# A change to a kernel

A Trainium2 kernel in raw Bass for eight cores. Each change is traced through the code before it is run; then its result is given, and at the end why.

## The inputs

From the reference program:

~~~python
D_MODEL = 2048
BATCH = 2
SEQ = 8192
DEPTH = 1
CHUNK = 64
D_MIX = D_MODEL
CONV_WIDTH = D_MIX // 2
CONV_HEADS = 8
CONV_HEAD_DIM = CONV_WIDTH // CONV_HEADS
CONV_K = 3
POOL_WIDTH = D_MIX - CONV_WIDTH
POOL_WINDOWS = (2, 4, 8, 16)
N_POOL_GROUPS = len(POOL_WINDOWS)
POOL_GROUP_DIM = POOL_WIDTH // N_POOL_GROUPS
IN_PROJ_WIDTH = 3 * CONV_WIDTH + POOL_WIDTH
D_FF = ((8 * D_MODEL // 3 + 255) // 256) * 256
EPS = 1e-6
kernel_name = "hybrid_shortconv_multiscale_pool_block"
def setup_inputs(seed: int = 0) -> dict:
    key = jax.random.key(seed)
    ks = jax.random.split(key, 16)
    L = DEPTH
    def nrm(k, shape, fan_in):
        return jax.random.normal(k, shape, jnp.float32) * (fan_in ** -0.5)
    def gain(k, shape):
        return 1.0 + 0.05 * jax.random.normal(k, shape, jnp.float32)
    return {
        "x": jax.random.normal(ks[0], (BATCH, SEQ, D_MODEL), jnp.float32),
        "ln_mix_pre": gain(ks[1], (L, D_MODEL)),
        "w_in": nrm(ks[2], (L, D_MODEL, IN_PROJ_WIDTH), D_MODEL),
        "conv_w": nrm(ks[3], (L, CONV_K, CONV_WIDTH), CONV_K),
        "pool_w": nrm(ks[4], (L, N_POOL_GROUPS, POOL_GROUP_DIM, POOL_GROUP_DIM), POOL_GROUP_DIM),
        "pool_scale": gain(ks[5], (L, POOL_WIDTH)),
        "w_out": nrm(ks[6], (L, D_MIX, D_MODEL), D_MIX),
        "ln_mix_post": gain(ks[7], (L, D_MODEL)),
        "ln_ffn_pre": gain(ks[8], (L, D_MODEL)),
        "w_gate": nrm(ks[9], (L, D_MODEL, D_FF), D_MODEL),
        "w_up": nrm(ks[10], (L, D_MODEL, D_FF), D_MODEL),
        "w_down": nrm(ks[11], (L, D_FF, D_MODEL), D_FF),
        "ln_ffn_post": gain(ks[12], (L, D_MODEL)),
    }
~~~

## The kernel

This version passes the check below. Parts that the changes do not touch are left out, as marked.

~~~python
import numpy as np
import concourse.bass as bass
import concourse.mybir as mybir
from concourse.bass_utils import run_bass_kernel_spmd
from contextlib import ExitStack
F32 = mybir.dt.float32
BF16 = mybir.dt.bfloat16
AF = mybir.ActivationFunctionType
ALU = mybir.AluOpType
N_CORES = 8
D = 2048
KC = 16
TT = 512
NTILE = 4
TOK = 2048
HALO = 16
DFF = 5632
FC = 44
EPS = 1e-6
NCONST = 160
C_G0, C_G1, C_G2, C_G3, C_CONV, C_PSC, C_INV = 0, 16, 32, 48, 64, 88, 96
STD_P = 3
class Count:
    def __init__(self, sem):
        self.sem, self.n, self.value = sem, 0, {}
    def tick(self, *events):
        self.n += 1
        for ev in events:
            self.value[ev] = self.n
        return 1
    def landed(self, *events):
        self.n += 16
        for ev in events:
            self.value[ev] = self.n
        return 16
    def at(self, *event):
        return self.value[event] if PASS["real"] else 1
    def has(self, *event):
        return event in self.value
PASS = {"real": False}
class Nothing:
    def then_inc(self, sem, n):
        return self
class Queue:
    def __init__(self, engine):
        self.engine, self.past = engine, {}
    def wait_ge(self, sem, value):
        if self.engine is None or self.past.get(sem.name, 0) >= value:
            return
        self.past[sem.name] = value
        self.engine.wait_ge(sem, value)
    def matmul(self, out, **kw):
        return self.engine.matmul(out, **kw) if self.engine is not None else Nothing()
    def activation(self, **kw):
        return self.engine.activation(**kw) if self.engine is not None else Nothing()
    def tensor_tensor(self, **kw):
        return self.engine.tensor_tensor(**kw) if self.engine is not None else Nothing()
    def tensor_scalar(self, **kw):
        return self.engine.tensor_scalar(**kw) if self.engine is not None else Nothing()
    def scalar_tensor_tensor(self, **kw):
        return self.engine.scalar_tensor_tensor(**kw) if self.engine is not None else Nothing()
    def memset(self, ap, value):
        return self.engine.memset(ap, value) if self.engine is not None else Nothing()
    def dma_start(self, **kw):
        return self.engine.dma_start(**kw) if self.engine is not None else Nothing()
class Ring:
    def __init__(self, slots):
        self.slots, self.turn, self.of, self.before, self.holder = list(slots), 0, {}, {}, {}
        self.kept = set()
    def take(self, *key, lo=0, keep=False):
        for _ in range(len(self.slots) + 1):
            if self.turn < lo:
                self.turn = lo
            s = self.slots[self.turn]
            self.turn = (self.turn + 1) % len(self.slots)
            if s not in self.kept:
                break
        else:
            raise RuntimeError("no buffer is free")
        if keep:
            self.kept.add(s)
        self.of[key], self.before[key] = s, self.holder.get(s)
        self.holder[s] = key
        return s
    def give(self, *key):
        self.kept.discard(self.of[key])
    def restart(self):
        self.turn, self.holder, self.kept = 0, {}, set()
def std_plan():
    plan, ns, nx, ng = {}, 0, 0, 0
    for m in range(1, 8 * STD_P + 1):
        st, x1, xg, closed = [], [], [], False
        if m >= 2:
            while ns < KC and 8.6 + 1.45 * ns < 1.73 * m:
                st.append(ns)
                ns += 1
                closed = ns == KC
            while nx < min(KC, ns + 4):
                x1.append(nx)
                nx += 1
            if ns == KC:
                for _ in range(3):
                    if ng < KC:
                        xg.append(ng)
                        ng += 1
        plan[m] = (st, closed, x1, xg)
    assert ns == KC
    return plan, list(range(ng, KC))
STD_PLAN, STD_REST = std_plan()
N_ACC = 3
J0 = 2
SEQ = [(par, j) for par in (0, 1) for j in range(J0)] + [(par, j) for j in range(J0, 8) for par in (0, 1)]
TAIL_PAIRS = [6, 7, 5, 0, 1, 2, 3, 4]
STEP = {pj: s for s, pj in enumerate(SEQ)}
POOLED = [s for s in range(16) if SEQ[s][1] % 2 == 1]
YP_AT = {s: s + 2 if SEQ[s][1] >= J0 or SEQ[s][0] == 1 else s + 1 for s in POOLED}
YP = {n: [s for s in POOLED if YP_AT[s] == n] for n in range(18)}
PST = {n: [s for s in POOLED if YP_AT[s] + 1 == n] for n in range(18)}
GROUPS = [(kind, f) for f in range(STD_P, 22) for kind in ("g", "u")]
NG = len(GROUPS)
NEXT_AT = {n + 14 * t + 1: (t, 2 * n) for t in range(2) for n in range(8)}
CONV_OUT_AT = [3, 4, 5, 7, 8, 9, 11, 12]
N_CONV_GU = 24
STD_F = [list(range(STD_P)), list(range(STD_P - 1, -1, -1))]
HALVES = [[(f, e2) for f in STD_F[par] for e2 in range(2)] for par in range(2)]
def std_unit(p, par, f, z):
    return ("std", p, par if f == 0 else 0, f, z)
# ... lines 128 to 141 left out
    slot, before, before_sums, before_isums, turn, holder = {}, {}, [], [], [0, 1, 2, 3, 4], {}
    for st in stages:
# ... lines 144 to 152 left out
        if st[0] in ("std", "gu"):
# ... lines 154 to 159 left out
STAGES, SLOT, BEFORE, BEFORE_SUMS, BEFORE_ISUMS = unit_stages()
PLACE = {st: n for n, st in enumerate(STAGES)}
def build_program():
    nc = bass.Bass("TRN2", target_bir_lowering=False)
    xt = nc.dram_tensor("xt", [NTILE, 128, KC, TT], F32, kind="ExternalInput").ap()
    xhalo_d = nc.dram_tensor("xhalo_d", [128, KC, HALO], F32, kind="ExternalInput").ap()
    consts_d = nc.dram_tensor("consts", [128, NCONST], F32, kind="ExternalInput").ap()
    w_in_d = nc.dram_tensor("wst_in", [16, 128, 4096], F32, kind="ExternalInput").ap()
    pool_w_d = nc.dram_tensor("pool_w", [4, 256, 256], F32, kind="ExternalInput").ap()
    w_out_d = nc.dram_tensor("wst_out", [8, 128, 4096], F32, kind="ExternalInput").ap()
    w_gu_d = nc.dram_tensor("wst_gu", [44, 128, 4096], F32, kind="ExternalInput").ap()
    w_dn_d = nc.dram_tensor("wst_dn", [8, 128, 11264], F32, kind="ExternalInput").ap()
    yT = nc.dram_tensor("yT", [NTILE, 128, KC, TT], F32, kind="ExternalOutput").ap()
    wo_bf = nc.dram_tensor("wo_bf", [8, 128, 4096], BF16, kind="Internal").ap()
    wd_bf = nc.dram_tensor("wd_bf", [8, 128, 11264], BF16, kind="Internal").ap()
    rsd = nc.dram_tensor("rsd", [2, 128, TT], F32, kind="Internal").ap()
    pool_w_v = pool_w_d.rearrange("g (kc p) j -> p g kc j", p=128)
    with ExitStack() as es:
        def sb(name, shape, dt):
            return es.enter_context(nc.sbuf_tensor(name, shape, dt))
        def count(name):
            return Count(es.enter_context(nc.semaphore(name)))
        XG = sb("XG", [128, 56, TT], BF16)
        F0 = sb("F0", [128, FC, TT], BF16)
        F1 = sb("F1", [128, FC, TT], BF16)
        units = [sb(f"unit{i}", [128, 4096], BF16) for i in range(5)]
        Tt = [sb(f"tt{i}", [128, TT], F32) for i in range(10)]
# ... lines 187 to 194 left out
        banks = [es.enter_context(nc.psum_tensor(f"bank{i}", [128, TT], F32)) for i in range(8)]
        mm, ac, dv = count("mm_done"), count("act_done"), count("vec_done")
        unit_in = [count(f"unit_in{i}") for i in range(5)]
        x_in = [[count(f"x{w}_in{i}") for i in range(8)] for w in range(2)]
# ... lines 199 to 213 left out
        def ps(*key):
            return banks[bank_ring.of[key]]
        def sqv(*key):
            i = sq_ring.of.get(key, 0)
            return Tt[7 + i // 2][:].bitcast(BF16)[:, (i % 2) * TT:(i % 2 + 1) * TT]
        def sc(*key):
            return Tt[sc_ring.of.get(key, 4)]
        def gt(*key):
            return Tt[gt_ring.of.get(key, 0)]
        def cst(c):
            return consts[:, c:c + 1]
        def f32v(ap):
            return ap.bitcast(F32).rearrange("p a b -> p (a b)")
        def xg(par, k):
            return XG[:, 16 * par + k, :]
        def mixed(par, k):
            if par == 0:
                return XG[:, 32 + k, :]
            return XG[:, 48 + k, :] if k < 8 else F0[:, k - 8, :]
        def ffv(par, i):
            if par:
                lo = 2 * i if i < 4 else 2 * i + 4
                return f32v(F0[:, lo:lo + 2, :])
            if i < 12:
                return f32v(XG[:, 32 + 2 * i:34 + 2 * i, :])
            return f32v(XG[:, 2 * i:2 * i + 2, :])
        def ffv2(par, n):
            if par == 0:
                t, lo = XG, 32 + 4 * n if n < 6 else 4 * n
            else:
                t, lo = F0, 4 * n if n < 2 else 4 * n + 4
            return t[:, lo:lo + 4, :].bitcast(F32).rearrange("p (k a) b -> p k (a b)", a=2)
        def xs(k, where=0):
            return f32v(F0[:, 12 + 2 * k:14 + 2 * k, :]) if where == 0 else f32v(XG[:, 16 + 2 * k:18 + 2 * k, :])
        def xs2(n, where=0):
            t = F0[:, 12 + 4 * n:16 + 4 * n, :] if where == 0 else XG[:, 16 + 4 * n:20 + 4 * n, :]
            return t.bitcast(F32).rearrange("p (k a) b -> p k (a b)", a=2)
        def x1v(i):
            return f32v(XG[:, 2 * i:2 * i + 2, :])
        def x1v2(n):
            return XG[:, 4 * n:4 * n + 4, :].bitcast(F32).rearrange("p (k a) b -> p k (a b)", a=2)
        def nxb(i):
            return f32v((F0, F1)[i // 2][:, 40 + 2 * (i % 2):42 + 2 * (i % 2), :])
        def mov(i):
            return f32v(F1[:, 2 * i:2 * i + 2, :])
        def wide(i):
            return f32v(F1[:, 32 + 3 * i:35 + 3 * i, :])[:, 0:528]
        def vbuf(par, j):
            return f32v(F0[:, 24:27, :])[:, 0:528] if par == 1 and j >= J0 else wide(1)
        def PL(i):
            return F1[:, 12 + i, :]
        poolw = F0[:, 8:12, :].rearrange("p a b -> p (a b)").rearrange("p (g k n) -> p g k n", g=4, k=2)
        def ffa(par, f):
            return (F0, F1)[par][:, f, :]
        def unit(st):
            return units[SLOT[st]]
        def unit_at(st):
            return unit_in[SLOT[st]]
        def quad(st, n):
            return unit(st)[:, 1024 * n:1024 * n + 1024]
        def SQ(z, n):
            return units[4][:, (2 * z + n) * 1024:(2 * z + n + 1) * 1024]
        def XB(lo):
            return XG[:, lo:lo + 8, :]
        IT1, IT2, IT3 = F0[:, 36:44, :], F1[:, 20:28, :], F0[:, 28:36, :]
        def IT4(lo, hi):
            if hi <= 4:
                return F1[:, 28 + lo:28 + hi, :]
            t = Tt[lo // 2 - 2][:].bitcast(BF16).rearrange("p (k n) -> p k n", n=TT)
            return t[:, lo % 2:lo % 2 + hi - lo, :]
        def csq(i):
            t = Tt[(3, 6)[(i // 2) % 2]][:].bitcast(BF16)
            return t[:, (i % 2) * TT:(i % 2 + 1) * TT]
        def tensor_program(q):
            def bank(*key, keep=False):
                b = bank_ring.take(*key, keep=keep)
                old = bank_ring.before[key]
                if old is not None and ac.has("bank", *old):
                    q.wait_ge(ac.sem, ac.at("bank", *old))
                if old is not None and dv.has("bank", *old):
                    q.wait_ge(dv.sem, dv.at("bank", *old))
                return banks[b]
            def unit_ready(st):
                q.wait_ge(unit_at(st).sem, unit_at(st).at(*st))
            def ones_mm(out, rhs, first, end):
                return q.matmul(out, lhsT=ones[:], rhs=rhs, start=first, stop=end)
            def first_norm(t):
                b = bank("x_stat", t, keep=True)
                for kc in range(KC):
                    src = ac if kc % 2 == 0 else dv
                    q.wait_ge(src.sem, src.at("x_sq", t, kc))
                    ones_mm(b[:], sqv("x_sq", t, kc), kc == 0, kc == KC - 1).then_inc(
                        mm.sem, mm.tick(("x_stat", t, kc), ("sq", "x_sq", t, kc)))
                bank_ring.give("x_stat", t)
            def in_stage(p):
                def cols(s):
                    j = SEQ[s][1]
                    u0, u1 = ("in", p, j, 0), ("in", p, j, 1)
                    return (("C", u0, 0), ("u", u0, 1), ("v", u1, 0), ("B", u1, 1))
                def wv(st, k, col):
                    o = (2 * col + k // 8) * 1024 + (k % 8) * 128
                    return unit(st)[:, o:o + 128]
                def halos(s, keep=False):
                    b = bank("halo", s, keep=keep)
                    q.wait_ge(dv.sem, dv.at("xgh"))
                    for hi, (name, st, col) in enumerate(cols(s)[:3]):
                        unit_ready(st)
                        for k in range(KC):
                            i = q.matmul(b[:, 16 * hi:16 * hi + HALO], lhsT=wv(st, k, col), rhs=xgh[:, k, :],
                                         start=k == 0, stop=k == KC - 1)
                    i.then_inc(mm.sem, mm.tick(("halo", s)))
                def M(s, part):
                    par, j = SEQ[s]
                    if p == 0 and s == 0:
                        if part == 1:
                            return
                        bs = {c[0]: bank("in", p, s, c[0]) for c in cols(s)}
                        for two in (cols(s)[:2], cols(s)[2:]):
                            unit_ready(two[0][1])
                            for k in range(KC):
                                q.wait_ge(dv.sem, dv.at("xg", p, par, k))
                                for name, st, col in two:
                                    i = q.matmul(bs[name][:], lhsT=wv(st, k, col), rhs=xg(par, k), start=k == 0, stop=k == KC - 1)
                                    if k == KC - 1:
                                        i.then_inc(mm.sem, mm.tick(("in", p, s, name)))
                    else:
                        for name, st, col in cols(s)[2 * part:2 * part + 2]:
                            b = bank("in", p, s, name)
                            unit_ready(st)
                            for k in range(KC):
                                q.wait_ge(dv.sem, dv.at("xg", p, par, k))
                                i = q.matmul(b[:], lhsT=wv(st, k, col), rhs=xg(par, k), start=k == 0, stop=k == KC - 1)
                            done = [("in", p, s, name)]
                            if par == 1 and name == "B":
                                done += [("unit", "in", p, j, 0), ("unit", "in", p, j, 1)]
                            i.then_inc(mm.sem, mm.tick(*done))
                    if p == 0 and par == 0 and part == 0:
                        halos(s)
                def stats(s):
                    for x in PST[s]:
                        pool_stats(p, x)
                    if s >= 1:
                        head_stats(p, s - 1)
                    for x in YP[s]:
                        pool_mm(p, x)
                def plain(s, col):
                    par, j = SEQ[s]
                    name, st, c = cols(s)[col]
                    b = bank("in", p, s, name)
                    unit_ready(st)
                    for k in range(KC):
                        i = q.matmul(b[:], lhsT=wv(st, k, c), rhs=xg(par, k), start=k == 0, stop=k == KC - 1)
                    done = [("in", p, s, name)]
                    if par == 1 and name == "B":
                        done.append(("unit", "in", p, j, 1))
                        if j == 7:
                            done.append(("in_done", p, 1))
                    i.then_inc(mm.sem, mm.tick(*done))
# ... lines 372 to 396 left out
                    q.wait_ge(dv.sem, dv.at("ic22", p, j))
                    product(a, quad(st, 3), lambda k: IT4(k, k + 1)[:, 0, :], False, ("in", p, s, "u"), ("unit", "in", p, j, 0))
                    bank_ring.give("ia", p, j)
                    plain(s, 3)
                    if p == 0:
                        bank_ring.give("halo", s)
                for s in range(16):
                    if SEQ[s][1] >= J0:
                        if SEQ[s][0] == 0:
                            seven(s)
                        else:
                            plain(s, 2)
                            stats(s)
                            plain(s, 3)
                        continue
                    M(s, 0)
                    stats(s)
                    if p == 0 and s == 1:
                        first_norm(1)
                    if p == 1 and s == 0:
                        acc_stats("rs3", 0, 1)
                    M(s, 1)
            def head_stats(p, s):
                par, j = SEQ[s]
                b = bank("hst", p, s)
                q.wait_ge(ac.sem, ac.at("y_sq", p, s))
                ones_mm(b[:], sqv("y_sq", p, s), True, True).then_inc(mm.sem, mm.tick(("hst", p, s), ("sq", "y_sq", p, s)))
            def pool_mm(p, s):
                par, j = SEQ[s]
                g = j // 2
                for e2 in range(2):
                    b = bank("yp", p, s, e2)
                    q.wait_ge(dv.sem, dv.at("pl", p, par, j))
                    q.wait_ge(poolw_in.sem, poolw_in.at("poolw", p))
                    for k in range(2):
                        i = q.matmul(b[:], lhsT=poolw[:, g, k, e2 * 128:(e2 + 1) * 128], rhs=PL(4 * par + (2 * g + k) % 4),
                                     start=k == 0, stop=k == 1)
                    i.then_inc(mm.sem, mm.tick(("yp", p, s, e2)))
            def pool_stats(p, s):
                b = bank("pst", p, s)
                for e2 in range(2):
                    q.wait_ge(ac.sem, ac.at("yp_sq", p, s, e2))
                    ones_mm(b[:], sqv("yp_sq", p, s, e2), e2 == 0, e2 == 1).then_inc(
                        mm.sem, mm.tick(("pst", p, s, e2), ("sq", "yp_sq", p, s, e2)))
            def acc_stats(what, p, par):
                b = bank(what, p, par)
                q.wait_ge(dv.sem, dv.at("acc_out", what, p, par))
                ones_mm(b[:], sqv("acc_out", what, p, par), True, True).then_inc(
                    mm.sem, mm.tick((what, p, par), ("sq", "acc_out", what, p, par)))
            def chain_stat(p, par, i):
                b = bank("cst", p, par, keep=True) if i == 0 else ps("cst", p, par)
                q.wait_ge(ac.sem, ac.at("x1_sq", p, par, i))
                ones_mm(b[:], csq(i), i == 0, i == KC - 1).then_inc(mm.sem, mm.tick(("cst", p, par, i)))
                if i == KC - 1:
                    bank_ring.give("cst", p, par)
            def out_tile(p, par):
                def block(i, lo, hi):
                    st = ("out", p, par, i // 2)
                    b = bank("out", p, par, i, keep=hi < KC) if lo == 0 else ps("out", p, par, i)
                    unit_ready(st)
                    w = unit(st)[:, :].rearrange("p (k n) -> p k n", n=256)
                    for k in range(lo, hi):
                        q.wait_ge(dv.sem, dv.at("mixed", p, par, k))
                        inst = q.matmul(b[:], lhsT=w[:, k, (i % 2) * 128:(i % 2 + 1) * 128], rhs=mixed(par, k),
                                        start=k == 0, stop=k == KC - 1)
                    if hi == KC:
                        bank_ring.give("out", p, par, i)
                        inst.then_inc(mm.sem, mm.tick(("out", p, par, i), ("unit", *st)))
# ... lines 465 to 485 left out
            def std_tile(p, par):
                m = 0
                for f in STD_F[par]:
                    for e2 in range(2):
                        for z in range(2):
# ... lines 491 to 493 left out
                            for h in range(2):
# ... lines 495 to 500 left out
                                if par == 0:
# ... lines 502 to 504 left out
                                    for x in STD_PLAN[m][0]:
                                        chain_stat(p, 1, x)
            def product(b, lhs, rhs, first, *done):
                for k in range(8):
                    i = q.matmul(b[:], lhsT=lhs[:, k * 128:(k + 1) * 128], rhs=rhs(k),
                                 start=first and k == 0, stop=k == 7, skip_group_check=not first)
                i.then_inc(mm.sem, mm.tick(*done))
            def xgk(lo):
                return lambda k: XG[:, lo + k, :]
            def gu_fast(p):
                for n in range(NG + 1):
# ... lines 516 to 542 left out
                    if p == 0 and n - 3 in NEXT_AT and NEXT_AT[n - 3][1] == KC - 2:
                        t = NEXT_AT[n - 3][0]
                        b = bank("nx_stat", t)
                        q.wait_ge(dv.sem, dv.at("nx_acc", t))
                        ones_mm(b[:], sqv("nx_acc", t), True, True).then_inc(mm.sem, mm.tick(("nx_stat", t), ("sq", "nx_acc", t)))
            def dn_tile(p, par):
                for c in range(8):
# ... lines 550 to 583 left out
        def scalar_program(q):
            def act(func, out, in_, *done, scale=1.0, bias=0.0):
                if func == AF.Copy:
                    return q.activation(out=out, in_=in_, func=func).then_inc(ac.sem, ac.tick(*done))
                return q.activation(out=out, in_=in_, func=func, scale=scale, bias=bias).then_inc(ac.sem, ac.tick(*done))
            def rsqrt(bank_key, n, out, *done):
                cols = out.shape[1]
                act(AF.Ln, out, ps(*bank_key)[:, 0:cols], ("bank", *bank_key), scale=1.0 / n, bias=EPS)
                q.wait_ge(ac.sem, ac.n)
                act(AF.Exp, out, out, *done, scale=-0.5)
            def sq_take(*key, lo=0):
                sq_ring.take(*key, lo=lo)
                old = sq_ring.before[key]
                if old is not None:
                    src = mm if mm.has("sq", *old) else dv
                    q.wait_ge(src.sem, src.at("sq", *old))
                return sqv(*key)
            def sc_take(*key):
                sc_ring.take(*key)
                old = sc_ring.before[key]
                if old is not None:
                    q.wait_ge(dv.sem, dv.at("sc", *old))
                return sc(*key)
            def gt_take(*key):
                gt_ring.take(*key)
                old = gt_ring.before[key]
                if old is not None:
                    q.wait_ge(dv.sem, dv.at("gt", *old))
                return gt(*key)
            def first_norm(t):
                for kc in range(KC):
                    if kc % 2 == 0:
                        out = sq_take("x_sq", t, kc)
                        q.wait_ge(x_in[0][kc // 2].sem, x_in[0][kc // 2].at("x", t, kc // 2))
                        act(AF.Square, out, xs(kc), ("x_sq", t, kc))
                    else:
                        sq_ring.take("x_sq", t, kc)
                q.wait_ge(mm.sem, mm.at("x_stat", t, KC - 1))
                rsqrt(("x_stat", t), D, Tt[t][:], ("x_rs", t))
            def heads(p, s):
                out = sc_take("head", p, s)
                q.wait_ge(mm.sem, mm.at("hst", p, s))
                rsqrt(("hst", p, s), 128, out[:], ("head", p, s))
            def pool_evac(p, s):
                for e2 in range(2):
                    q.wait_ge(mm.sem, mm.at("yp", p, s, e2))
                    if s > POOLED[0]:
                        q.wait_ge(dv.sem, dv.at("pool", p, POOLED[POOLED.index(s) - 1], e2))
                    act(AF.Copy, mov(4 + e2), ps("yp", p, s, e2)[:], ("yp", p, s, e2))
                    out = sq_take("yp_sq", p, s, e2)
                    act(AF.Square, out, ps("yp", p, s, e2)[:], ("yp_sq", p, s, e2), ("bank", "yp", p, s, e2))
            def pools(p, s):
                out = sc_take("pool", p, s)
                q.wait_ge(mm.sem, mm.at("pst", p, s, 1))
                rsqrt(("pst", p, s), 256, out[:], ("pool_rs", p, s))
            def in_stage(p):
                def folds(s):
                    par, j = SEQ[s]
                    if j >= J0 and par == 0:
                        q.wait_ge(mm.sem, mm.at("iP1", p, j))
                        q.wait_ge(dv.sem, dv.at("cu", p, s - 1))
                        act(AF.Copy, mov(0), ps("ia", p, j)[:], ("is1", p, j))
                        q.wait_ge(mm.sem, mm.at("iP5", p, j))
                        act(AF.Copy, Tt[9][:], ps("ib", p, j)[:], ("is5", p, j))
                        q.wait_ge(mm.sem, mm.at("iP6", p, j))
                        act(AF.Copy, Tt[6][:], ps("ia", p, j)[:], ("ih2", p, j))
# ... lines 650 to 673 left out
                def E1(s):
# ... lines 675 to 679 left out
                    elif s >= 1:
                        q.wait_ge(dv.sem, dv.at("pl", p, *SEQ[3 if s > 3 else s - 1]))
                    if p == 1 and s == 2 * J0 + 1:
                        q.wait_ge(y_out[5].sem, y_out[5].at("y", 0, 1, 5))
# ... lines 684 to 698 left out
                def y_square(s):
                    out = sq_take("y_sq", p, s)
                    q.wait_ge(dv.sem, dv.at("y", p, s))
                    act(AF.Square, out, mov(2 + s % 2), ("y_sq", p, s))
                if p == 1:
                    q.wait_ge(dv.sem, dv.at("xg", 1, 1, KC - 1))
                for s in range(16):
                    if p == 0 and s == 1:
# ... lines 707 to 721 left out
            def acc_rsqrt(what, p, par, out):
                q.wait_ge(mm.sem, mm.at(what, p, par))
                rsqrt((what, p, par), D, out[:], (what, p, par))
            def evac(what, p, par, i, out):
                key = (what, p, par, i)
                q.wait_ge(mm.sem, mm.at(*key))
                if i == 0:
                    act(AF.Square, Tt[2][:], ps(*key)[:], ("e_sq", *key))
                else:
                    sq = sq_take("e_sq", *key)
                    act(AF.Square, sq, ps(*key)[:], ("e_sq", *key))
                act(AF.Copy, out, ps(*key)[:], ("e", *key), ("bank", *key))
                if i == KC - 1:
                    sq_ring.take("acc_out", {"out": "rs1", "dn": "rs3"}[what], p, par)
# ... lines 736 to 750 left out
            def chain_sq(p, par, i):
                if i >= 4:
                    q.wait_ge(mm.sem, mm.at("cst", p, par, i - 4))
                q.wait_ge(dv.sem, dv.at("x1", p, par, i))
                act(AF.Square, csq(i), xs(i, par), ("x1_sq", p, par, i))
            def chain_rsqrt(p, par):
                q.wait_ge(mm.sem, mm.at("cst", p, par, KC - 1))
                rsqrt(("cst", p, par), D, Tt[1][:], ("rs2", p, par))
# ... lines 759 to 778 left out
                def silu(n):
                    f, e2 = HALVES[par][n]
                    if n >= 2:
                        f0, e0 = HALVES[par][n - 2]
                        q.wait_ge(dv.sem, dv.at("ff", p, par, 2 * f0 + e0))
                    elif par == 1:
                        q.wait_ge(dv.sem, dv.at("ff", p, 0, 4 + n))
                    q.wait_ge(mm.sem, mm.at("std", p, par, f, e2, 0))
                    act(AF.Silu, Tt[(4, 9)[n % 2]][:], ps("std", p, par, f, e2, 0)[:], ("silu", p, par, n),
                        ("bank", "std", p, par, f, e2, 0))
# ... lines 789 to 804 left out
                def fin(n, bank_key, idx):
                    if GROUPS[n][0] == "g":
                        act(AF.Silu, gt_take("gsilu", p, n, idx)[:], ps(*bank_key)[:], ("gsilu", p, n, idx), ("bank", *bank_key))
# ... lines 808 to 846 left out
            def evac_dn(p, par, i):
                if i == 0:
                    if par == 0:
                        q.wait_ge(dv.sem, dv.at("ff", p, 0, FC - 1))
                        q.wait_ge(rs_io[1].sem, rs_io[1].at("rs_out", 1))
                    else:
                        q.wait_ge(dv.sem, dv.at("acc_out", "rs3", p, 0))
                evac("dn", p, par, i, ffv(par, i))
            def dn_tile(p, par):
                for c in range(8):
                    if par == 1 and c == 0:
                        acc_rsqrt("rs3", p, 0, Tt[3])
                    if c >= 1:
                        evac_dn(p, par, 2 * c - 2)
                        evac_dn(p, par, 2 * c - 1)
                evac_dn(p, par, 14)
                evac_dn(p, par, 15)
# ... lines 864 to 878 left out
            acc_rsqrt("rs3", 1, 1, Tt[3])
        def vector_program(q):
            def tt(out, in0, in1, op, *done):
                return q.tensor_tensor(out=out, in0=in0, in1=in1, op=op).then_inc(dv.sem, dv.tick(*done))
            def stt(out, in0, scalar, in1, op1, *done):
                return q.scalar_tensor_tensor(out=out, in0=in0, scalar=scalar, in1=in1, op0=ALU.mult, op1=op1).then_inc(
                    dv.sem, dv.tick(*done))
            def own():
                q.wait_ge(dv.sem, dv.n)
            def first_norm(t):
                for kc in range(1, KC, 2):
                    old = sq_ring.before.get(("x_sq", t, kc))
                    if old is not None:
                        src = mm if mm.has("sq", *old) else ac
                        q.wait_ge(src.sem, src.at("sq", *old))
                    q.wait_ge(x_in[0][kc // 2].sem, x_in[0][kc // 2].at("x", t, kc // 2))
                    tt(sqv("x_sq", t, kc), xs(kc), xs(kc), ALU.mult, ("x_sq", t, kc))
                q.wait_ge(ac.sem, ac.at("x_rs", t))
                for kc in range(KC):
                    stt(xg(t, kc), xs(kc), cst(C_G0 + kc), Tt[t][:], ALU.mult, ("xg", 0, t, kc))
            def heads(p, s):
                par, j = SEQ[s]
                q.wait_ge(ac.sem, ac.at("head", p, s))
                q.wait_ge(dv.sem, dv.at("y", p, s))
                tt(mixed(par, j), mov(2 + s % 2), sc("head", p, s)[:], ALU.mult, ("mixed", p, par, j), ("sc", "head", p, s))
            def pools(p, s):
                par, j = SEQ[s]
                q.wait_ge(ac.sem, ac.at("pool_rs", p, s))
                for e2 in range(2):
                    c = j - 1 + e2
                    if p == 1 and par == 1 and c < 8:
                        q.wait_ge(y_out[c // 4].sem, y_out[c // 4].at("y", 0, 1, c // 4))
                    stt(mixed(par, 8 + c), mov(4 + e2), cst(C_PSC + c), sc("pool", p, s)[:], ALU.mult,
                        ("mixed", p, par, 8 + c), ("pool", p, s, e2), ("sc", "pool", p, s))
            def window_sums(p, s):
# ... lines 914 to 942 left out
            def in_stage(p):
                cu, pp = wide(0), mov(1)
                def E0(s):
# ... lines 946 to 958 left out
                    if s >= 1 and 2 * p + SEQ[s - 1][0] < NTILE - 1:
                        q.wait_ge(ac.sem, ac.at("carry_cu", 2 * p + SEQ[s - 1][0], SEQ[s - 1][1]))
                    if s >= 1:
                        q.wait_ge(dv.sem, dv.at("pp", p, s - 1))
# ... lines 963 to 967 left out
                    own()
                    q.tensor_scalar(out=pp, in0=cu[:, 2:2 + TT], scalar1=cst(C_CONV + 16 + j), scalar2=None, op0=ALU.mult).then_inc(
                        dv.sem, dv.tick(("pp0", p, s)))
                    if t > 0:
# ... lines 972 to 976 left out
                def gate(s):
                    q.wait_ge(mm.sem, mm.at("in", p, s, "B"))
                    if s >= 2:
                        q.wait_ge(ac.sem, ac.at("y_sq", p, s - 2))
                    q.wait_ge(dv.sem, dv.at("pp", p, s))
                    if s >= 2:
                        q.wait_ge(dv.sem, dv.at("mixed", p, *SEQ[s - 2]))
                    tt(mov(2 + s % 2), pp, ps("in", p, s, "B")[:], ALU.mult, ("y", p, s), ("bank", "in", p, s, "B"))
                    if SEQ[s][1] < J0:
                        window_sums(p, s)
                def sums_a(j):
                    st, z = ("in", p, j, 0), j % 2
                    q.wait_ge(unit_at(st).sem, unit_at(st).at(*st))
                    if j >= J0 + 2:
                        q.wait_ge(mm.sem, mm.at("iP6", p, j - 2))
                    tt(SQ(z, 0), quad(st, 2), quad(st, 3), ALU.add, ("iS1", p, j))
                    own()
                    tt(SQ(z, 1), SQ(z, 0), quad(st, 0), ALU.subtract, ("iS2", p, j))
# ... lines 995 to 1019 left out
                        q.wait_ge(dv.sem, dv.at("xg", p, 1, KC - 1))
# ... lines 1021 to 1073 left out
            def chain_scale(p, par, i):
                stt(mov(i), mov(i), cst(C_G1 + i), Tt[0][:], ALU.mult, ("ms", p, par, i))
            def chain_start(p, par):
                q.wait_ge(ac.sem, ac.at("rs1", p, par))
                q.wait_ge(ac.sem, ac.at("e", "out", p, par, 0))
                chain_scale(p, par, 0)
            def chain_x1(p, par, i):
                if i + 1 < KC:
                    q.wait_ge(ac.sem, ac.at("e", "out", p, par, i + 1))
                    chain_scale(p, par, i + 1)
                q.wait_ge(x_in[par][i // 2].sem, x_in[par][i // 2].at("x", 2 * p + par, i // 2, "r"))
                q.wait_ge(dv.sem, dv.at("ms", p, par, i))
                tt(xs(i, par), mov(i), xs(i, par), ALU.add, ("x1", p, par, i))
            def chain_xf(p, par, i):
                q.wait_ge(ac.sem, ac.at("rs2", p, par))
                if par == 1:
                    q.wait_ge(x1_out[1][i // 4].sem, x1_out[1][i // 4].at("x1", p, 1, i // 4))
                q.wait_ge(dv.sem, dv.at("x1", p, par, i))
                if par == 1 and i >= 1:
                    q.wait_ge(dv.sem, dv.at("xf", p, 1, i // 2))
                stt(xg(par, i), xs(i, par), cst(C_G2 + i), Tt[1][:], ALU.mult, ("xf", p, par, i))
# ... lines 1095 to 1114 left out
                def gated(n):
                    f, e2 = HALVES[par][n]
                    q.wait_ge(mm.sem, mm.at("std", p, par, f, e2, 1))
                    q.wait_ge(ac.sem, ac.at("silu", p, par, n))
                    tt(ffa(par, 2 * f + e2), ps("std", p, par, f, e2, 1)[:], Tt[(4, 9)[n % 2]][:], ALU.mult,
                       ("ff", p, par, 2 * f + e2), ("std_end", p, par), ("bank", "std", p, par, f, e2, 1))
# ... lines 1121 to 1147 left out
                def sums_a(n):
                    st, z = ("gu", p, n), n % 2
                    q.wait_ge(unit_at(st).sem, unit_at(st).at(*st))
                    if n >= 2:
                        q.wait_ge(mm.sem, mm.at("P6", p, n - 2))
                    tt(SQ(z, 0), quad(st, 2), quad(st, 3), ALU.add, ("S1", p, n))
                    own()
                    tt(SQ(z, 1), SQ(z, 0), quad(st, 0), ALU.subtract, ("S2", p, n))
                    tt(quad(st, 2), quad(st, 0), quad(st, 2), ALU.subtract, ("S3", p, n))
                def sums_b(n):
                    st = ("gu", p, n)
                    q.wait_ge(mm.sem, mm.at("P1", p, n))
                    q.wait_ge(dv.sem, dv.at("S3", p, n))
                    tt(quad(st, 0), quad(st, 1), SQ(n % 2, 1), ALU.subtract, ("S4", p, n))
                def fin(n, bank_key, idx, par, f):
                    if GROUPS[n][0] == "u":
                        q.wait_ge(ac.sem, ac.at("gsilu", p, n - 1, idx))
                        tt(ffa(par, f), ps(*bank_key)[:], gt("gsilu", p, n - 1, idx)[:], ALU.mult, ("ff", p, par, f),
                           ("bank", *bank_key), ("gt", "gsilu", p, n - 1, idx))
# ... lines 1167 to 1215 left out
            def tail_start(p, par):
                q.wait_ge(ac.sem, ac.at("rs3", p, par))
            def tail_scale(p, par, i):
                q.wait_ge(ac.sem, ac.at("e", "dn", p, par, i))
                stt(ffv(par, i), ffv(par, i), cst(C_G3 + i), Tt[3][:], ALU.mult, ("fs", p, par, i))
            def tail_add(i):
                q.wait_ge(dv.sem, dv.at("fs", 1, 1, i))
                q.wait_ge(x1_back[i // 2].sem, x1_back[i // 2].at("x1", i // 2))
                tt(x1v(i), ffv(1, i), x1v(i), ALU.add, ("y", i))
            def next_x(t, n, i):
                q.wait_ge(chunk_in[i].sem, chunk_in[i].at("op", t, n))
                q.wait_ge(rs_io[t].sem, rs_io[t].at("rs_in", t))
                stt(xg(t, n), Tt[i][:], cst(C_G0 + n), Tt[t][:], ALU.mult, ("xg", 1, t, n))
# ... lines 1229 to 1269 left out
        def gpsimd_program(q):
            state = {"load": 0, "conv": 0}
            def load(st):
# ... lines 1273 to 1283 left out
                    src = w_in_d[2 * st[2] + st[3]]
                elif st[0] == "out":
                    src = wo_bf[st[3]]
                    q.wait_ge(CONV_OF("wo", st[3]).sem, CONV_OF("wo", st[3]).at("wo", st[3]))
                elif st[0] == "std":
                    src = w_gu_d[2 * st[3] + st[4]]
                elif st[0] == "gu":
                    src = w_gu_d[2 * STD_P + st[2]]
                else:
                    size = 4096 if st[4] < 2 else 3072
                    src = wd_bf[st[3]][:, st[4] * 4096:st[4] * 4096 + size]
                    for i in range(4):
                        q.wait_ge(CONV_OF("wd", st[3], i).sem, CONV_OF("wd", st[3], i).at("wd", st[3], i))
                if PLACE[st] == 0:
                    q.wait_ge(x_in[0][4].sem, x_in[0][4].at("x", 0, 4))
                elif PLACE[st] < 4:
                    q.wait_ge(x_in[0][6].sem, x_in[0][6].at("x", 0, 6))
                b = 2048 if size == 4096 else 1024
                q.dma_start(out=unit(st)[:, 0:size].rearrange("p (a b) -> p a b", b=b),
                            in_=src.rearrange("p (a b) -> p a b", b=b)).then_inc(unit_in[s].sem, unit_in[s].landed(st))
            def done(*used):
                for st in used:
                    gone.add(st)
                while state["load"] < len(STAGES):
                    st = STAGES[state["load"]]
                    if BEFORE[st] is not None and BEFORE[st] not in gone:
                        return
                    load(st)
                    state["load"] += 1
            def convert(dst, src, *key):
                c = conv[state["conv"] % 4]
                conv_at[key] = state["conv"] % 4
                state["conv"] += 1
                if c.n:
                    q.wait_ge(c.sem, c.n)
                q.dma_start(out=dst, in_=src).then_inc(c.sem, c.landed(key))
            def CONV_OF(*key):
                return conv[conv_at.get(key, 0)]
            def load_pw(p):
                if p == 1:
                    q.wait_ge(mm.sem, mm.at("dn", 0, 0, KC - 1))
                q.dma_start(out=poolw, in_=pool_w_v).then_inc(poolw_in.sem, poolw_in.landed(("poolw", p)))
            def conv_out(u):
                convert(wo_bf[u].rearrange("p (a b) -> p a b", b=2048), w_out_d[u].rearrange("p (a b) -> p a b", b=2048), "wo", u)
            def conv_dn(u):
                c, i = divmod(u, 4)
                convert(wd_bf[c][:, i * 2816:(i + 1) * 2816].rearrange("p (a b) -> p a b", b=1408),
                        w_dn_d[c][:, i * 2816:(i + 1) * 2816].rearrange("p (a b) -> p a b", b=1408), "wd", c, i)
            def add_y(p, par, n):
                q.wait_ge(x1_out[par][n].sem, x1_out[par][n].at("x1", p, par, n))
                q.wait_ge(dv.sem, dv.at("fs", p, par, 2 * n + 1))
                q.dma_start(out=yT[2 * p + par][:, 2 * n:2 * n + 2, :], in_=ffv2(par, n), accum_op=ALU.add).then_inc(
                    y_out[n].sem, y_out[n].landed(("y", p, par, n)))
# ... lines 1337 to 1379 left out
        def sync_program(q):
            def load_x(t, n, where, *ev):
                c = x_in[where][n]
                q.dma_start(out=xs2(n, where), in_=xt[t][:, 2 * n:2 * n + 2, :]).then_inc(c.sem, c.landed(ev))
            def store_x1(p, par, n):
                q.wait_ge(dv.sem, dv.at("x1", p, par, 2 * n + 1))
                c = x1_out[par][n]
                q.dma_start(out=yT[2 * p + par][:, 2 * n:2 * n + 2, :], in_=xs2(n, par)).then_inc(c.sem, c.landed(("x1", p, par, n)))
            def reload_x1(n):
                q.wait_ge(x1_out[1][n].sem, x1_out[1][n].at("x1", 1, 1, n))
                c = x1_back[n]
                q.dma_start(out=x1v2(n), in_=yT[3][:, 2 * n:2 * n + 2, :]).then_inc(c.sem, c.landed(("x1", n)))
            def store_y(n):
                q.wait_ge(dv.sem, dv.at("y", 2 * n + 1))
                q.dma_start(out=yT[3][:, 2 * n:2 * n + 2, :], in_=x1v2(n)).then_inc(y_end[n].sem, y_end[n].landed(("y", n)))
            def load_chunk(t, kc, i, *ev):
                q.dma_start(out=Tt[i][:], in_=xt[t][:, kc, :]).then_inc(chunk_in[i].sem, chunk_in[i].landed(ev))
            q.dma_start(out=consts[:], in_=consts_d).then_inc(consts_in.sem, consts_in.landed(("consts",)))
            q.dma_start(out=xhalo[:], in_=xhalo_d).then_inc(halo_in.sem, halo_in.landed(("halo",)))
            for n in range(8):
                load_x(0, n, 0, "x", 0, n)
            for n in range(8):
                q.wait_ge(dv.sem, dv.at("xg", 0, 0, 2 * n + 1))
                load_x(1, n, 0, "x", 1, n)
            for p in range(2):
                if p == 0:
                    for n in range(3):
                        q.wait_ge(dv.sem, dv.at("xg", 0, 1, 2 * n + 1))
                        load_x(0, n, 0, "x", 0, n, "r")
                else:
                    for n in range(3):
                        q.wait_ge(y_out[n + 2].sem, y_out[n + 2].at("y", 0, 1, n + 2))
                        load_x(2, n, 0, "x", 2, n, "r")
                q.wait_ge(mm.sem, mm.at("in_done", p, 1))
                for n in (4, 5, 6, 7, 3):
                    if n == 3:
                        q.wait_ge(dv.sem, dv.at("pl", p, 1, 7))
                        if p == 0:
                            q.wait_ge(ac.sem, ac.at("carry_v", 1, 7))
# ... lines 1419 to 1428 left out
                if p == 0:
                    q.wait_ge(x1_out[0][7].sem, x1_out[0][7].at("x1", 0, 0, 7))
                    q.wait_ge(dv.sem, dv.at("xf", 0, 0, KC - 1))
                    for n in range(32):
                        if n >= 4:
                            q.wait_ge(ac.sem, ac.at("nx_sq", *divmod(n - 4, KC)))
                        if n == KC:
                            q.wait_ge(ac.sem, ac.at("nx_rs", 0))
                            q.dma_start(out=rsd[0], in_=Tt[7][:]).then_inc(rs_io[0].sem, rs_io[0].landed(("rs_out", 0)))
                        c = next_in[n % 4]
                        q.dma_start(out=nxb(n % 4), in_=xt[2 + n // KC][:, n % KC, :]).then_inc(
                            c.sem, c.landed(("nx", n // KC, n % KC)))
                    q.wait_ge(ac.sem, ac.at("nx_rs", 1))
                    q.dma_start(out=rsd[1], in_=Tt[7][:]).then_inc(rs_io[1].sem, rs_io[1].landed(("rs_out", 1)))
                    q.wait_ge(dv.sem, dv.at("ff", 0, 0, FC - 1))
                    for t in range(2):
                        q.wait_ge(rs_io[t].sem, rs_io[t].at("rs_out", t))
                        q.dma_start(out=Tt[t][:], in_=rsd[t]).then_inc(rs_io[t].sem, rs_io[t].landed(("rs_in", t)))
                    for n in range(KC):
                        if n >= 2:
                            q.wait_ge(dv.sem, dv.at("xg", 1, 0, n - 2))
                        load_chunk(2, n, (6, 9)[n % 2], "op", 0, n)
                if p == 1:
# ... lines 1452 to 1456 left out
                if p == 0:
                    for n in range(KC):
                        q.wait_ge(dv.sem, dv.at("xg", 1, 1, n - 4) if n >= 4 else dv.at("xg", 1, 0, KC - 1))
                        load_chunk(3, n, (4, 5, 6, 9)[n % 4], "op", 1, n)
            for n in range(N_ACC, 8):
# ... lines 1462 to 1480 left out
        def _(e):
            sync_program(Queue(e))
        @block.gpsimd
        def _(e):
            gpsimd_program(Queue(e))
        @block.tensor
        def _(e):
            tensor_program(Queue(e))
        @block.scalar
        def _(e):
            scalar_program(Queue(e))
        @block.vector
        def _(e):
            vector_program(Queue(e))
    return nc
_PROGRAM = None
def _host_layout(x, ln_mix_pre, w_in, conv_w, pool_w, pool_scale, w_out, ln_mix_post,
# ... lines 1498 to 1506 left out
    def stage_major(w, ncol):
        K, N = w.shape
        return np.ascontiguousarray(
            w.reshape(K // 128, 128, N // ncol, ncol).transpose(2, 1, 0, 3).reshape(N // ncol, 128, (K // 128) * ncol))
# ... lines 1511 to 1517 left out
    def pk(v):
        return np.asarray(v, f32).reshape(-1, 128).T
# ... lines 1520 to 1531 left out
        xt = np.ascontiguousarray(
            x[b, q * TOK:(q + 1) * TOK, :].reshape(NTILE, TT, KC, 128).transpose(0, 3, 2, 1))
# ... lines 1534 to 1536 left out
        cst = base.copy()
# ... lines 1538 to 1544 left out
def kernel(x, ln_mix_pre, w_in, conv_w, pool_w, pool_scale, w_out, ln_mix_post,
# ... lines 1546 to 1549 left out
    if _PROGRAM is None:
        _PROGRAM = build_program()
# ... lines 1552 to 1559 left out
~~~

## The check

Each version is built for the chip and then run in the instruction-level simulator with its race detector on. The run must end, and the outputs must be finite and agree with the reference within bounds. A version can fail by a data race, a semaphore race, a deadlock, NaN or inf, wrong values, a read of memory that it has not written, or a refusal by the build. The simulator fills memory that was never written with NaN and refuses most reads of bytes that still belong to an earlier tile. The race detector takes semaphore waits and drains, with what follows from them, as order. Queue order serves between TensorE's matmuls and transposes, except in the row-tile case below; on another engine it does not order a compute instruction's write after an earlier compute instruction's read, whatever the distance. It also counts as data races, when nothing orders them, two engines on one PSUM bank and 32-partition quadrant, reads included; two matmuls from different row tiles of one tiling mode into one bank and quadrant; and two Pool instructions in which different Q7 cores both read or both write the same 16 partitions, the cores being counted from each operand's start partition. A wait on an engine's compute instruction covers its earlier compute instructions. Most reads of SBUF or PSUM bytes last written under another tensor's name are refused, padding included.

## Change 1, to the kernel above

~~~diff
--- before.py
+++ after.py
@@ -109,7 +109,7 @@
 STD_PLAN, STD_REST = std_plan()
 N_ACC = 3
 J0 = 2
-SEQ = [(par, j) for par in (0, 1) for j in range(J0)] + [(par, j) for j in range(J0, 8) for par in (0, 1)]
+SEQ = [(par, j) for j in range(8) for par in (0, 1)]
 TAIL_PAIRS = [6, 7, 5, 0, 1, 2, 3, 4]
 STEP = {pj: s for s, pj in enumerate(SEQ)}
 POOLED = [s for s in range(16) if SEQ[s][1] % 2 == 1]
@@ -248,6 +248,12 @@
         def xs2(n, where=0):
             t = F0[:, 12 + 4 * n:16 + 4 * n, :] if where == 0 else XG[:, 16 + 4 * n:20 + 4 * n, :]
             return t.bitcast(F32).rearrange("p (k a) b -> p k (a b)", a=2)
+        def xo(n, blocks):
+            lo = 2 * n
+            t = XG[:, 36 + lo:36 + lo + 2 * blocks, :] if n < 10 else F1[:, lo:lo + 2 * blocks, :]
+            return t.bitcast(F32).rearrange("p (k a) b -> p k (a b)", a=2)
+        def x0(t, k):
+            return xs(k) if t == 0 else xo(k, 1)[:, 0, :]
         def x1v(i):
             return f32v(XG[:, 2 * i:2 * i + 2, :])
         def x1v2(n):
@@ -409,10 +415,10 @@
                             stats(s)
                             plain(s, 3)
                         continue
+                    if p == 0 and s == 1:
+                        first_norm(1)
                     M(s, 0)
                     stats(s)
-                    if p == 0 and s == 1:
-                        first_norm(1)
                     if p == 1 and s == 0:
                         acc_stats("rs3", 0, 1)
                     M(s, 1)
@@ -614,8 +620,8 @@
                 for kc in range(KC):
                     if kc % 2 == 0:
                         out = sq_take("x_sq", t, kc)
-                        q.wait_ge(x_in[0][kc // 2].sem, x_in[0][kc // 2].at("x", t, kc // 2))
-                        act(AF.Square, out, xs(kc), ("x_sq", t, kc))
+                        q.wait_ge(x_in[t][kc // 2].sem, x_in[t][kc // 2].at("x", t, kc // 2))
+                        act(AF.Square, out, x0(t, kc), ("x_sq", t, kc))
                     else:
                         sq_ring.take("x_sq", t, kc)
                 q.wait_ge(mm.sem, mm.at("x_stat", t, KC - 1))
@@ -891,11 +897,11 @@
                     if old is not None:
                         src = mm if mm.has("sq", *old) else ac
                         q.wait_ge(src.sem, src.at("sq", *old))
-                    q.wait_ge(x_in[0][kc // 2].sem, x_in[0][kc // 2].at("x", t, kc // 2))
-                    tt(sqv("x_sq", t, kc), xs(kc), xs(kc), ALU.mult, ("x_sq", t, kc))
+                    q.wait_ge(x_in[t][kc // 2].sem, x_in[t][kc // 2].at("x", t, kc // 2))
+                    tt(sqv("x_sq", t, kc), x0(t, kc), x0(t, kc), ALU.mult, ("x_sq", t, kc))
                 q.wait_ge(ac.sem, ac.at("x_rs", t))
                 for kc in range(KC):
-                    stt(xg(t, kc), xs(kc), cst(C_G0 + kc), Tt[t][:], ALU.mult, ("xg", 0, t, kc))
+                    stt(xg(t, kc), x0(t, kc), cst(C_G0 + kc), Tt[t][:], ALU.mult, ("xg", 0, t, kc))
             def heads(p, s):
                 par, j = SEQ[s]
                 q.wait_ge(ac.sem, ac.at("head", p, s))
@@ -1296,8 +1302,10 @@
                         q.wait_ge(CONV_OF("wd", st[3], i).sem, CONV_OF("wd", st[3], i).at("wd", st[3], i))
                 if PLACE[st] == 0:
                     q.wait_ge(x_in[0][4].sem, x_in[0][4].at("x", 0, 4))
+                elif PLACE[st] == 1:
+                    q.wait_ge(x_in[0][6].sem, x_in[0][6].at("x", 0, 6))
                 elif PLACE[st] < 4:
-                    q.wait_ge(x_in[0][6].sem, x_in[0][6].at("x", 0, 6))
+                    q.wait_ge(x_in[1][5].sem, x_in[1][5].at("x", 1, 5))
                 b = 2048 if size == 4096 else 1024
                 q.dma_start(out=unit(st)[:, 0:size].rearrange("p (a b) -> p a b", b=b),
                             in_=src.rearrange("p (a b) -> p a b", b=b)).then_inc(unit_in[s].sem, unit_in[s].landed(st))
@@ -1398,9 +1406,11 @@
             q.dma_start(out=xhalo[:], in_=xhalo_d).then_inc(halo_in.sem, halo_in.landed(("halo",)))
             for n in range(8):
                 load_x(0, n, 0, "x", 0, n)
+            first = ("in", 0, 0, 0)
+            q.wait_ge(unit_at(first).sem, unit_at(first).at(*first))
             for n in range(8):
-                q.wait_ge(dv.sem, dv.at("xg", 0, 0, 2 * n + 1))
-                load_x(1, n, 0, "x", 1, n)
+                q.dma_start(out=xo(2 * n, 2), in_=xt[1][:, 2 * n:2 * n + 2, :]).then_inc(
+                    x_in[1][n].sem, x_in[1][n].landed(("x", 1, n)))
             for p in range(2):
                 if p == 0:
                     for n in range(3):
~~~

### Trace

1. The hunks in order.
 - `SEQ` becomes (0,0),(1,0),(0,1),(1,1),(0,2),… Derived tables follow: POOLED, YP_AT, YP, PST, STEP.
 - New views `xo` (XG rows 36–55, F1 rows 20–31) and `x0`.
 - Tensor `in_stage`: `first_norm(1)` moves from after `stats(1)` to before `M(1, 0)`.
 - Scalar and vector `first_norm`: operand `x0(t, kc)`, semaphores `x_in[t]`.
 - Gpsimd `load`: PLACE 1 waits on x tile 0 chunk 6; PLACE 2 and 3 wait on x tile 1 chunk 5.
 - Sync: waits for the first weight unit, then loads tile 1 into `xo` with no wait on `xg`.

2. SEQ. POOLED was [1,3,6,7,…] and becomes [2,3,6,7,…]. YP_AT[2] = 3 and YP_AT[3] = 5, so PST[4] = {2} and PST[6] = {3}. Step 4 is now a `seven` step with a pool statistic. In the steady part s=7 has YP_AT 9 and PST 10, also a par-0 step, so even steps carry PST entries already. The body of `seven` is partly left out. Unit stages still finish in j order, since `("unit", "in", p, j, …)` is ticked at par 1 (unit 0 from j = 2 on at par 0), and both pars still take the j in order.

3. Does (1,0), directly after (0,0), get its carry? `E0` waits for `carry_cu` of `SEQ[s - 1]`; at s=1 that is (tile 0, j 0), exactly the needed one. The `carry_v` side lies in left-out lines.

4. Views. `xo(2n, 2)` for n=0..4 starts at XG row 36+4n: 36, 40, 44, 48, 52, ending at 56, the size of XG. For n=5..7 it takes F1 rows 20–23, 24–27, 28–31. `x0(1, k)` gives XG 36+2k for k<10 and F1 2k otherwise, the same bytes. Shapes are [128, 2, 512] fp32, matching the source. In bounds, and written by DMA before the first read through `x_in[1]`.

5. Who else writes those rows? `mixed(1, 0)` is XG row 48, which `xo` chunk 3 holds. `heads(0, 1)` waits for `dv.at("y", p, s)`, and y(0,1) needs B of s=1, hence `xg(0,1,*)`; that wait on the vector semaphore covers the earlier reads of `xo`. `mixed(0, 0)` is row 32, outside. IT2 and IT4 use F1 20–31; a printed wait on `dv.at("xg", p, 1, KC - 1)` stands in the vector in-stage, though its surroundings are left out. No collision is shown by the printed lines.

6. Loads. Sync waits for unit ("in",0,0,0), whose load waits only for x tile 0 chunk 4, issued earlier by sync. PLACE 2 waits for x tile 1 chunk 5, issued after that. No cycle here. `x_in[1][n]` is counted 16 for the first load, and later loads continue from there through `Count`.

7. The moved `first_norm(1)` on TensorE. Moving it is needed in one respect: `M(1, 0)` now has par 1 and waits for `xg(0,1,k)`, which depends on `x_rs(1)` and so on `x_stat(1,15)`. New tensor order: M(0), `stats(0)` (no head statistics), then `x_stat(1,0..15)`, M(1,0), then `stats(1)`, which calls `head_stats(0, 0)`. Before, `head_stats(0, 0)` preceded `x_stat(1, *)`. Question: does anything in the norm depend on `head_stats(0, 0)`?

8. Both share `sq_ring`. `y_square(0)` does `sq_take("y_sq", p, s)`; `first_norm` takes sixteen slots with key `("x_sq", t, kc)`. A taker of a used slot waits with `q.wait_ge(src.sem, src.at("sq", *old))`, or on VectorE for odd kc the same through `sq_ring.before`. For old = ("y_sq",0,0) the release is the tick `("sq", "y_sq", p, s)` in `head_stats(0, 0)`. The question is then whether ScalarE takes y_sq(0,0) before the x_sq(1,*) slots; that call order is in left-out lines.

9. The order can be settled from the passing version. There the tensor queue ran `stats(1)`, with `q.wait_ge(ac.sem, ac.at("y_sq", p, s))` for s=0, before `first_norm(1)`. ScalarE's `first_norm(1)` ends in `q.wait_ge(mm.sem, mm.at("x_stat", t, KC - 1))`. Had `y_square(0)` followed it on ScalarE, ScalarE would have waited for x_stat(1,15) while TensorE waited for y_sq(0,0): a deadlock in a version that passes. So `y_square(0)` precedes `first_norm(1)` on ScalarE. No hunk touches that loop, and SEQ[0] is (0,0) both times, so the order stands.

10. Can the sixteen takes miss the slot of y_sq(0,0)? `sqv` maps slot i to `Tt[7 + i // 2]`, and Tt has ten tiles, so at most six slots exist. `sq_take` in `first_norm` uses lo=0, and `take` walks the whole ring; none of the printed sq takes passes `keep`. With four slots, y_sq(0,0) in slot a is followed by x_sq(1,0), (1,1), (1,2) in the next three and x_sq(1,3) back in a. With six slots it is x_sq(1,5). If other takes stand between, it is an earlier kc. Each case lies within the sixteen.

11. Run with four slots and nothing between. TensorE does x_stat(1,0), (1,1), (1,2), then waits for dv x_sq(1,3). VectorE at kc=3 finds before = ("y_sq",0,0) and waits for the mm value of `head_stats(0, 0)`. That value is larger than the one of x_stat(1,15), because its tick now comes later in tensor program order. TensorE cannot reach it: it sits at x_stat(1,3). ScalarE at an even kc would stop in the same way. The cycle is TensorE → VectorE or ScalarE → TensorE, on every schedule. In the old order head_stats(0,0) came first, so the slot was free.

12. Remaining places. The bank ring shift (x_stat(1) before the s=1 banks) adds no visible cycle: `bank_ring.give` frees x_stat, and the others wait for consumers of s=0 or of the norms before it. The Trainium skill's overview says that engines run in parallel and synchronise only through semaphores, so nothing else can free the slot.

13. Weighing. The new buffers appear sound in the printed lines, and their races close. The moved `first_norm(1)` leaves the release of the y_sq(0,0) slot behind matmuls that need that slot. It comes early, in the first in-stage, and does not depend on timing. The forecast is a deadlock.

Verdict before the run: it deadlocks (chance of passing: 5 in 100).

### Result

The version deadlocked.

~~~text
DeadlockException: Deadlock detected!
simulate(): machine quiescent with 5 timeline(s) still parked — deadlock:
  Core 0: PE waits for DVE, DVE waits for PE.
  Core 0: PE is stuck at I-1191 (EventSemaphore, just before kernel.py:53): vec_done (Sem102) is 52 and must be >= 53. DVE I-16113 (TensorTensor, kernel.py:57) would add 1, but comes 2 instructions after I-16111, where DVE is stuck; 1632 more instructions would add to it.
  Core 0: DVE is stuck at I-16111 (EventSemaphore, just before kernel.py:57): mm_done (Sem100) is 25 and must be >= 41. PE I-1192 (Matmult, kernel.py:53) would add 1, but comes 1 instruction after I-1191, where PE is stuck; 1185 more instructions would add to it.
  Core 0: PL is stuck at I-355 (EventSemaphore, just before kernel.py:65): mm_done (Sem100) is 25 and must be >= 43. PE I-1192 (Matmult, kernel.py:53) would add 1, but comes 1 instruction after I-1191, where PE is stuck; 1185 more instructions would add to it.
  Core 0: ACT is stuck at I-13628 (EventSemaphore, just before kernel.py:55): mm_done (Sem100) is 25 and must be >= 27. PE I-1192 (Matmult, kernel.py:53) would add 1, but comes 1 instruction after I-1191, where PE is stuck; 1185 more instructions would add to it.
  Core 0: SP is stuck at I-65 (EventSemaphore, just before kernel.py:65): vec_done (Sem102) is 52 and must be >= 61. DVE I-16113 (TensorTensor, kernel.py:57) would add 1, but comes 2 instructions after I-16111, where DVE is stuck; 1632 more instructions would add to it.
~~~

## Trying a fix

Steps 7 to 11 found it. PE holds at 25 before `x_stat(1,3)`, wanting `vec_done` 53, `x_sq(1,3)`; DVE wants `mm_done` 41, the tick of `head_stats(0, 0)`, behind x_stat(1,15) and two `M(1, 0)` ticks. The repair must put `stats(1)` before the moved `first_norm(1)`.

~~~diff
--- before.py
+++ after.py
@@ -417,7 +417,9 @@
                         continue
                     if p == 0 and s == 1:
+                        stats(s)
                         first_norm(1)
                     M(s, 0)
-                    stats(s)
+                    if p == 1 or s != 1:
+                        stats(s)
                     if p == 1 and s == 0:
                         acc_stats("rs3", 0, 1)
~~~

`head_stats(0, 0)` needs only y_sq(0,0), which needs step 0 alone; `PST[1]` and `YP[1]` are empty, so nothing else moves. Its tick then precedes every x_stat(1,*), and `first_norm(1)` still precedes `M(1, 0)`. The bank ring shifts by one entry, onto banks that step 0 frees or that are free without it. The main risk is a second fault hidden by the early stop, in left-out lines that use the `xo` rows or the new step order. Chance of passing: 66 in 100.

The patched version passed the check.

The run confirms that the cycle is gone, in the simulator, not on a chip. The patch cures the fault and keeps the change's buffers and new order, but x_stat(1,0..2) can no longer run ahead of `head_stats(0, 0)`. "must put `stats(1)`" is too strong: `head_stats(0, 0)` ahead of x_stat(1,3) is enough. "onto banks that step 0 frees" guesses at the left-out bank ring.

## Why change 1 failed

The deciding rule comes from the code: a buffer's release must not sit on a queue behind an instruction that needs that buffer refilled. Before the change, `stats(s)` stood ahead of `first_norm(1)`, so the slot's release was always issued first. The waits are real semaphore waits between engines, so a chip would hang too (not run).

The trace in hindsight. The forecast of a deadlock was right. Step 11 decided it: its case of four slots with nothing between is the one that the counts fit. Steps 8 and 9 met a left-out ScalarE call order; step 9 inferred it from the passing version's queue order, and the cycle that ran bears this out. Steps 10 and 11 left the slot count open, bounded by six. Steps 2, 3, 5 and 12 leaned partly on left-out lines, and the pass of the patched version supports their closing, in the simulator only.

To carry over. When a block of matmuls moves earlier on a queue and refills a shared buffer ring, list the earlier holders of those slots. Check that each holder's releasing matmul is still issued before the first matmul that needs the refilled slot.
